# FFN1 with paged decode attention alongside it: timetable period and value window, key ring depth, and head sums split between the vector and scalar engines

A Trainium2 kernel in raw Bass, reviewed for correctness before it was run.

## The reference

~~~python
import math, functools
import jax, jax.numpy as jnp
from jax import lax
import numpy as np
D_MODEL = 1024
BATCH = 1
SEQ = 1024
DEPTH = 1
DEC_BATCH = 8
DEC_SEQ = 1
PAST_LEN = 8192
PAGE_SIZE = 128
MIX_WIDTH = D_MODEL
SB_WIDTH = MIX_WIDTH // 2
SSM_WIDTH = MIX_WIDTH - SB_WIDTH
SB_HEAD_DIM = 64
SB_HEADS = SB_WIDTH // SB_HEAD_DIM
SB_BIAS_INIT = -8.0
SSM_GROUP = 16
SSM_GROUPS = SSM_WIDTH // SSM_GROUP
SSM_STATE = 64
D_FF = 2816
N_MEM = 256
X_HEADS = 4
X_HEAD_DIM = D_MODEL // X_HEADS
Q_BLOCK = 128
EPS = 1e-6
DT_MIN = 0.001
DT_MAX = 0.1
A_RE_CLIP = -1e-4
kernel_name = 'hymba_stickbreak_s5_macaron_step'
F32 = jnp.float32
def rmsnorm(x, g):
    xf = x.astype(F32)
    y = xf * lax.rsqrt(jnp.mean(xf * xf, axis=-1, keepdims=True) + EPS)
    return (y * g.astype(F32)).astype(x.dtype)
def half_ffn(x, g, w_gate, w_up, w_down):
    h = rmsnorm(x, g)
    return x + 0.5 * ((jax.nn.silu(h @ w_gate) * (h @ w_up)) @ w_down)
def sb_weights(z, q_pos, k_pos):
    mask = k_pos[None, :] < q_pos[:, None]
    log_keep = jnp.where(mask, jax.nn.log_sigmoid(-z), 0.0)
    after = lax.cumsum(log_keep, axis=z.ndim - 1, reverse=True) - log_keep
    return jnp.where(mask, jnp.exp(jax.nn.log_sigmoid(z) + after), 0.0)
def sb_prompt(q, k, v, bias):
    b, l, h, d = q.shape
    nb = l // Q_BLOCK
    scale = d ** -0.5
    k_pos = jnp.arange(l)
    bias_f = bias.astype(F32)[None, :, None, None]
    qb = q.reshape(b, nb, Q_BLOCK, h, d).transpose(1, 0, 2, 3, 4)
    qpos = jnp.arange(l).reshape(nb, Q_BLOCK)
    def block(args):
        q_blk, q_p = args
        z = jnp.einsum('bqhd,bkhd->bhqk', q_blk, k).astype(F32) * scale + bias_f
        w = sb_weights(z, q_p, k_pos)
        return jnp.einsum('bhqk,bkhd->bqhd', w.astype(v.dtype), v)
    o = lax.map(block, (qb, qpos))
    return o.transpose(1, 0, 2, 3, 4).reshape(b, l, h * d)
def sb_sample(q, k_new, v_new, bias, k_past, v_past):
    b, l, h, d = q.shape
    past = k_past.shape[1]
    scale = d ** -0.5
    q_pos = past + jnp.arange(l)
    k_pos = jnp.arange(past + l)
    bias_f = bias.astype(F32)[None, :, None, None]
    z = jnp.concatenate([jnp.einsum('bqhd,bkhd->bhqk', q, k_past),
                         jnp.einsum('bqhd,bkhd->bhqk', q, k_new)], axis=-1).astype(F32) * scale + bias_f
    w = sb_weights(z, q_pos, k_pos).astype(v_new.dtype)
    o = (jnp.einsum('bhqk,bkhd->bqhd', w[..., :past], v_past)
         + jnp.einsum('bhqk,bkhd->bqhd', w[..., past:], v_new))
    return o.reshape(b, l, h * d)
def s5_discretize(a_re, a_im, log_dt, b_re, b_im):
    dt = jnp.exp(log_dt.astype(F32))[:, None]
    lam_re = jnp.minimum(a_re.astype(F32), A_RE_CLIP)
    lam_im = a_im.astype(F32)
    mag = jnp.exp(lam_re * dt)
    ab_re = mag * jnp.cos(lam_im * dt)
    ab_im = mag * jnp.sin(lam_im * dt)
    den = lam_re * lam_re + lam_im * lam_im
    nr = ab_re - 1.0
    f_re = (nr * lam_re + ab_im * lam_im) / den
    f_im = (ab_im * lam_re - nr * lam_im) / den
    br = b_re.astype(F32)
    bi = b_im.astype(F32)
    bb_re = f_re[..., None] * br - f_im[..., None] * bi
    bb_im = f_re[..., None] * bi + f_im[..., None] * br
    return ab_re, ab_im, bb_re, bb_im
def _complex_affine_combine(e1, e2):
    a1r, a1i, b1r, b1i = e1
    a2r, a2i, b2r, b2i = e2
    return (a2r * a1r - a2i * a1i, a2r * a1i + a2i * a1r,
            a2r * b1r - a2i * b1i + b2r, a2r * b1i + a2i * b1r + b2i)
def s5_mix(u, s0_re, s0_im, a_re, a_im, log_dt, b_re, b_im, c_re, c_im, d_skip, w_glu, b_glu):
    bsz, l, _ = u.shape
    uf = u.astype(F32)
    ug = uf.reshape(bsz, l, SSM_GROUPS, SSM_GROUP)
    ab_re, ab_im, bb_re, bb_im = s5_discretize(a_re, a_im, log_dt, b_re, b_im)
    bu_re = jnp.einsum('blgc,gpc->blgp', ug, bb_re)
    bu_im = jnp.einsum('blgc,gpc->blgp', ug, bb_im)
    a_r = jnp.broadcast_to(ab_re, bu_re.shape)
    a_i = jnp.broadcast_to(ab_im, bu_im.shape)
    p_re, p_im, s_re, s_im = lax.associative_scan(
        _complex_affine_combine, (a_r, a_i, bu_re, bu_im), axis=1)
    if s0_re is not None:
        s0r = s0_re.astype(F32)[:, None]
        s0i = s0_im.astype(F32)[:, None]
        s_re, s_im = (s_re + p_re * s0r - p_im * s0i,
                      s_im + p_re * s0i + p_im * s0r)
    y = (jnp.einsum('blgp,gcp->blgc', s_re, c_re.astype(F32))
         - jnp.einsum('blgp,gcp->blgc', s_im, c_im.astype(F32)))
    y = y.reshape(bsz, l, SSM_WIDTH) + d_skip.astype(F32) * uf
    g = jax.nn.gelu(y)
    out = g * jax.nn.sigmoid(g @ w_glu.astype(F32) + b_glu.astype(F32))
    return out.astype(u.dtype), s_re[:, -1], s_im[:, -1]
def memory_kv(mem, g_mem, w_xk, w_xv):
    b, m, _ = mem.shape
    hm = rmsnorm(mem, g_mem)
    return ((hm @ w_xk).reshape(b, m, X_HEADS, X_HEAD_DIM),
            (hm @ w_xv).reshape(b, m, X_HEADS, X_HEAD_DIM))
def cross_attend(h, w_xq, w_xo, mem_k, mem_v):
    b, l, _ = h.shape
    q = (h @ w_xq).reshape(b, l, X_HEADS, X_HEAD_DIM)
    s = jnp.einsum('blhd,bmhd->bhlm', q, mem_k).astype(F32) * (X_HEAD_DIM ** -0.5)
    p = jax.nn.softmax(s, axis=-1).astype(mem_v.dtype)
    o = jnp.einsum('bhlm,bmhd->blhd', p, mem_v).reshape(b, l, D_MODEL)
    return o @ w_xo
def layer_step(x, lp, sb_fn, s0_re, s0_im, mem_k, mem_v):
    b, l, _ = x.shape
    x = half_ffn(x, lp['g_ffn1'], lp['w_ffn1_gate'], lp['w_ffn1_up'], lp['w_ffn1_down'])
    h = rmsnorm(x, lp['g_mix'])
    proj = h @ lp['w_in']
    q, k, v, u = jnp.split(proj, [SB_WIDTH, 2 * SB_WIDTH, 3 * SB_WIDTH], axis=-1)
    q = q.reshape(b, l, SB_HEADS, SB_HEAD_DIM)
    k = k.reshape(b, l, SB_HEADS, SB_HEAD_DIM)
    v = v.reshape(b, l, SB_HEADS, SB_HEAD_DIM)
    o_sb = sb_fn(q, k, v, lp['sb_bias'])
    o_ssm, s_re, s_im = s5_mix(u, s0_re, s0_im, lp['ssm_a_re'], lp['ssm_a_im'], lp['ssm_log_dt'],
                               lp['ssm_b_re'], lp['ssm_b_im'], lp['ssm_c_re'], lp['ssm_c_im'],
                               lp['ssm_d'], lp['w_glu'], lp['b_glu'])
    mixed = jnp.concatenate([rmsnorm(o_sb, lp['g_sb_out']), rmsnorm(o_ssm, lp['g_ssm_out'])], axis=-1)
    x = x + mixed @ lp['w_out']
    x = x + cross_attend(rmsnorm(x, lp['g_xattn']), lp['w_xq'], lp['w_xo'], mem_k, mem_v)
    x = half_ffn(x, lp['g_ffn2'], lp['w_ffn2_gate'], lp['w_ffn2_up'], lp['w_ffn2_down'])
    return x, k, v, s_re, s_im
def setup_inputs(seed: int = 0) -> dict:
    key = jax.random.key(seed)
    ks = iter(jax.random.split(key, 48))
    def nrm(shape, scale):
        return jax.random.normal(next(ks), shape, F32) * scale
    def gain(shape):
        return 1.0 + 0.02 * jax.random.normal(next(ks), shape, F32)
    L = DEPTH
    n_pages = PAST_LEN // PAGE_SIZE
    n_used = DEC_BATCH * n_pages
    n_pool = n_used + max(1, n_used // 4)
    dm = D_MODEL ** -0.5
    inp = {}
    inp['x_prompt'] = nrm((BATCH, SEQ, D_MODEL), 1.0)
    inp['x_sample'] = nrm((DEC_BATCH, DEC_SEQ, D_MODEL), 1.0)
    inp['cache_k'] = nrm((L, n_pool, PAGE_SIZE, SB_HEADS, SB_HEAD_DIM), 1.0)
    inp['cache_v'] = nrm((L, n_pool, PAGE_SIZE, SB_HEADS, SB_HEAD_DIM), 1.0)
    inp['state_ssm_re'] = nrm((L, DEC_BATCH, SSM_GROUPS, SSM_STATE), 0.5)
    inp['state_ssm_im'] = nrm((L, DEC_BATCH, SSM_GROUPS, SSM_STATE), 0.5)
    inp['cache_mem_k'] = nrm((L, DEC_BATCH, N_MEM, X_HEADS, X_HEAD_DIM), 1.0)
    inp['cache_mem_v'] = nrm((L, DEC_BATCH, N_MEM, X_HEADS, X_HEAD_DIM), 1.0)
    inp['page_table'] = jax.random.permutation(next(ks), n_pool)[:n_used].reshape(
        DEC_BATCH, n_pages).astype(jnp.int32)
    inp['mem_prompt'] = nrm((BATCH, N_MEM, D_MODEL), 1.0)
    inp['g_ffn1'] = gain((L, D_MODEL))
    inp['w_ffn1_gate'] = nrm((L, D_MODEL, D_FF), dm)
    inp['w_ffn1_up'] = nrm((L, D_MODEL, D_FF), dm)
    inp['w_ffn1_down'] = nrm((L, D_FF, D_MODEL), D_FF ** -0.5)
    inp['g_mix'] = gain((L, D_MODEL))
    inp['w_in'] = nrm((L, D_MODEL, 3 * SB_WIDTH + SSM_WIDTH), dm)
    inp['sb_bias'] = SB_BIAS_INIT + nrm((L, SB_HEADS), 0.1)
    inp['ssm_a_re'] = -0.5 + nrm((L, SSM_GROUPS, SSM_STATE), 0.01)
    inp['ssm_a_im'] = (jnp.pi * jnp.arange(SSM_STATE, dtype=F32))[None, None, :] + nrm(
        (L, SSM_GROUPS, SSM_STATE), 0.01)
    inp['ssm_log_dt'] = jax.random.uniform(next(ks), (L, SSM_GROUPS), F32,
                                           math.log(DT_MIN), math.log(DT_MAX))
    inp['ssm_b_re'] = nrm((L, SSM_GROUPS, SSM_STATE, SSM_GROUP), (2 * SSM_GROUP) ** -0.5)
    inp['ssm_b_im'] = nrm((L, SSM_GROUPS, SSM_STATE, SSM_GROUP), (2 * SSM_GROUP) ** -0.5)
    inp['ssm_c_re'] = nrm((L, SSM_GROUPS, SSM_GROUP, SSM_STATE), (2 * SSM_STATE) ** -0.5)
    inp['ssm_c_im'] = nrm((L, SSM_GROUPS, SSM_GROUP, SSM_STATE), (2 * SSM_STATE) ** -0.5)
    inp['ssm_d'] = nrm((L, SSM_WIDTH), 1.0)
    inp['w_glu'] = nrm((L, SSM_WIDTH, SSM_WIDTH), SSM_WIDTH ** -0.5)
    inp['b_glu'] = nrm((L, SSM_WIDTH), 0.01)
    inp['g_sb_out'] = gain((L, SB_WIDTH))
    inp['g_ssm_out'] = gain((L, SSM_WIDTH))
    inp['w_out'] = nrm((L, MIX_WIDTH, D_MODEL), MIX_WIDTH ** -0.5)
    inp['g_xattn'] = gain((L, D_MODEL))
    inp['g_mem'] = gain((L, D_MODEL))
    inp['w_xq'] = nrm((L, D_MODEL, D_MODEL), dm)
    inp['w_xk'] = nrm((L, D_MODEL, D_MODEL), dm)
    inp['w_xv'] = nrm((L, D_MODEL, D_MODEL), dm)
    inp['w_xo'] = nrm((L, D_MODEL, D_MODEL), dm)
    inp['g_ffn2'] = gain((L, D_MODEL))
    inp['w_ffn2_gate'] = nrm((L, D_MODEL, D_FF), dm)
    inp['w_ffn2_up'] = nrm((L, D_MODEL, D_FF), dm)
    inp['w_ffn2_down'] = nrm((L, D_FF, D_MODEL), D_FF ** -0.5)
    inp['g_final'] = gain((D_MODEL,))
    return inp
def reference(x_prompt, x_sample, cache_k, cache_v, state_ssm_re, state_ssm_im,
              cache_mem_k, cache_mem_v, page_table, mem_prompt,
              g_ffn1, w_ffn1_gate, w_ffn1_up, w_ffn1_down, g_mix, w_in, sb_bias,
              ssm_a_re, ssm_a_im, ssm_log_dt, ssm_b_re, ssm_b_im, ssm_c_re, ssm_c_im,
              ssm_d, w_glu, b_glu, g_sb_out, g_ssm_out, w_out,
              g_xattn, g_mem, w_xq, w_xk, w_xv, w_xo,
              g_ffn2, w_ffn2_gate, w_ffn2_up, w_ffn2_down, g_final):
    dec_b = page_table.shape[0]
    yp, ys = x_prompt, x_sample
    kp_l, vp_l, ks_l, vs_l = [], [], [], []
    srp_l, sip_l, srs_l, sis_l = [], [], [], []
    mkp_l, mvp_l = [], []
    for l in range(DEPTH):
        lp = dict(g_ffn1=g_ffn1[l], w_ffn1_gate=w_ffn1_gate[l], w_ffn1_up=w_ffn1_up[l],
                  w_ffn1_down=w_ffn1_down[l], g_mix=g_mix[l], w_in=w_in[l], sb_bias=sb_bias[l],
                  ssm_a_re=ssm_a_re[l], ssm_a_im=ssm_a_im[l], ssm_log_dt=ssm_log_dt[l],
                  ssm_b_re=ssm_b_re[l], ssm_b_im=ssm_b_im[l], ssm_c_re=ssm_c_re[l],
                  ssm_c_im=ssm_c_im[l], ssm_d=ssm_d[l], w_glu=w_glu[l], b_glu=b_glu[l],
                  g_sb_out=g_sb_out[l], g_ssm_out=g_ssm_out[l], w_out=w_out[l],
                  g_xattn=g_xattn[l], w_xq=w_xq[l], w_xo=w_xo[l],
                  g_ffn2=g_ffn2[l], w_ffn2_gate=w_ffn2_gate[l], w_ffn2_up=w_ffn2_up[l],
                  w_ffn2_down=w_ffn2_down[l])
        mk_p, mv_p = memory_kv(mem_prompt, g_mem[l], w_xk[l], w_xv[l])
        yp, kp, vp, srp, sip = layer_step(yp, lp, sb_prompt, None, None, mk_p, mv_p)
        k_past = cache_k[l][page_table].reshape(dec_b, -1, SB_HEADS, SB_HEAD_DIM)
        v_past = cache_v[l][page_table].reshape(dec_b, -1, SB_HEADS, SB_HEAD_DIM)
        sb_fn = functools.partial(sb_sample, k_past=k_past, v_past=v_past)
        ys, ksm, vsm, srs, sis = layer_step(ys, lp, sb_fn, state_ssm_re[l], state_ssm_im[l],
                                            cache_mem_k[l], cache_mem_v[l])
        kp_l.append(kp); vp_l.append(vp); ks_l.append(ksm); vs_l.append(vsm)
        srp_l.append(srp); sip_l.append(sip); srs_l.append(srs); sis_l.append(sis)
        mkp_l.append(mk_p); mvp_l.append(mv_p)
    y_prompt = rmsnorm(yp, g_final)
    y_sample = rmsnorm(ys, g_final)
    return (y_prompt, y_sample,
            jnp.stack(kp_l), jnp.stack(vp_l), jnp.stack(ks_l), jnp.stack(vs_l),
            jnp.stack(srp_l), jnp.stack(sip_l), jnp.stack(srs_l), jnp.stack(sis_l),
            jnp.stack(mkp_l), jnp.stack(mvp_l))
_drawn_inputs = setup_inputs
def setup_inputs(seed=0):
    import zlib
    import numpy as np
    out = dict(_drawn_inputs(seed))
    spreads = {}
    factors = {'g_ffn1': 5.635,
     'g_mix': 2.701,
     'ssm_a_re': 58.089,
     'b_glu': 37.161,
     'g_sb_out': 96.24,
     'g_ssm_out': 84.588,
     'g_xattn': 44.762,
     'g_mem': 8.319,
     'g_ffn2': 24.536}
    for name, (base, spread) in spreads.items():
        noise = np.random.default_rng([zlib.crc32(name.encode()), seed]).standard_normal(out[name].shape)
        drawn = base * np.exp(spread * noise) if base else spread * noise
        out[name] = __import__('jax').numpy.asarray(drawn.astype(out[name].dtype))
    for name, factor in factors.items():
        out[name] = (out[name] * factor).astype(out[name].dtype)
    return out
~~~

## The kernel before

This version passed the check below.

Parts that the change does not touch are left out, as marked.

~~~python
import math
from contextlib import ExitStack
import concourse.bass as bass
from concourse import mybir
from concourse.alu_op_type import AluOpType as ALU
F32 = mybir.dt.float32
F32R = mybir.dt.float32r
I32 = mybir.dt.int32
ACT = mybir.ActivationFunctionType
AX = mybir.AxisListType
ds = bass.ds
P = 128
EPS = 1e-6
KD = 8
NP = 1024
NS = 8
NT = NP + NS
D = 1024
FF = 2816
RAW_RING = 2
W_RING = 3
PROMPT_TILES = [(0, 512), (512, 512)]
ALL_TILES = [(0, 344), (344, 344), (688, 344)]
PI2_MID = 0.0019350051879882812
PI2_LOW = 2 * math.pi - 6.28125 - PI2_MID
PI_BELOW = 3.1415925
class Stream:
# ... lines 28 to 32 left out
    def credits_dve(self, dve):
        dve.sem_inc(self.lo_done, RAW_RING)
    def load(self, eng, n, c, src, shape=None):
        eng.wait_ge(self.lo_done, n + 1)
        dst = self.k.raw[:, c % RAW_RING, 0:self.width]
        if shape:
            dst = dst.rearrange("p (k m) -> p k m", k=shape)
        eng.dma_start(dst, src).then_inc(self.landed[c % RAW_RING], 16)
    def hi(self, act, n, c, turn, free=None, used=None):
        act.wait_ge(self.landed[c % RAW_RING], turn * 16)
# ... lines 43 to 49 left out
    def ready(self, pe, n):
        pe.wait_ge(self.lo_done, n + 1 + RAW_RING)
def each_unit(eng, count, body):
    full = count // 6
    if full > 1:
        with eng.Fori(0, full) as i:
            for c in range(6):
                body(i * 6 + c, c, i * 3 + (c // 2 + 1))
# ... lines 58 to 60 left out
    for n in range(full * 6, count):
        body(n, n % 6, n // 2 + 1)
def three_passes(pe, out, whi, wlo, rhi, rlo, first, last):
    pe.matmul(out, whi, rhi, start=first, stop=False)
    pe.matmul(out, whi, rlo, start=False, stop=False)
    return pe.matmul(out, wlo, rhi, start=False, stop=last)
class Norm:
    def __init__(self, k, name, tiles, src, blocks, gain, hi, lo, square, tmp, root, aux, banks, first=None):
# ... lines 69 to 73 left out
    def act(self, act):
        B = self.blocks
# ... lines 76 to 101 left out
    def pe(self, pe):
        B = self.blocks
# ... lines 104 to 108 left out
    def dve(self, v):
        B = self.blocks
# ... lines 111 to 143 left out
class Late:
# ... lines 145 to 149 left out
    def at(self, m):
        t, k = divmod(m, KD)
        return (t, k) + tuple(self.tiles[t])
    def count(self):
        return len(self.tiles) * KD
    def hi(self, act, m):
        t, k, t0, n = self.at(m)
# ... lines 157 to 204 left out
    def inverse_rms(self, t):
        t0, n = self.tiles[t]
        return self.root[:, t0:t0 + n]
class Project:
    def __init__(self, k, name, count, src, hi, lo, tiles, banks, blocks=KD, late=None):
# ... lines 210 to 215 left out
    def bank(self, c, t):
        return self.banks[(c * len(self.tiles) + t) % len(self.banks)]
    def units(self, eng, body):
        if self.late:
            for n in range(self.count):
                body(n, n % 6, n // 2 + 1)
        else:
            each_unit(eng, self.count, body)
    def sp(self, sp):
        self.units(sp, lambda n, c, turn: self.w.load(sp, n, c, self.src(n, c, turn - 1), self.blocks))
    def credits_dve(self, v):
        self.w.credits_dve(v)
    def credits_drain(self, eng):
        eng.sem_inc(self.drained, len(self.banks))
    def act(self, act, drain=None, ahead=True):
        T = len(self.tiles)
# ... lines 232 to 244 left out
    def act_ahead(self, act):
        if not self.late:
            for n in range(3):
                self.w.hi(act, n, n, n // 2 + 1)
            return
        for m in range(self.late.count()):
            self.late.hi(act, m)
# ... lines 252 to 258 left out
    def dve_ahead(self, v):
        if not self.late:
            for n in range(3):
                self.w.lo(v, n, n)
            return
        for m in range(self.late.count()):
            self.late.lo(v, m)
# ... lines 266 to 270 left out
    def dve(self, v, drain=None, ahead=True):
        T = len(self.tiles)
# ... lines 273 to 281 left out
        if ahead:
            self.dve_ahead(v)
        self.units(v, step)
    def pe(self, pe):
        T = len(self.tiles)
        pe.sem_inc(self.summed, W_RING * T)
        def step(n, c, turn):
            self.w.ready(pe, n)
            for t, (t0, size) in enumerate(self.tiles):
                pe.wait_ge(self.drained, n * T + (t + 1))
                for k in range(self.blocks):
                    if self.late and n == 0:
                        self.late.operand(pe, t, k)
                    i = three_passes(pe, self.k.ps[self.bank(c, t)][:, 0:size],
                                     self.k.whi[c % 3][:, k * P:(k + 1) * P], self.k.wlo[c % 3][:, k * P:(k + 1) * P],
                                     self.hi_[:, k, t0:t0 + size], self.lo_[:, k, t0:t0 + size], k == 0,
                                     k == self.blocks - 1)
                i.then_inc(self.summed, 1)
                if self.late and n == 1:
                    self.late.sums(pe, t)
        self.units(pe, step)
class Timetable:
    PER_GROUP = 12
    TICKS = 132
    PERIOD = 14
    CHUNKS = 32
    QUADS = 16
    V_TICKS = 12
    KEEP, SOFT, SUMS, LATER, TRI, LOGW, WEIGH, VALUES = range(1, 9)
    OWN = COLUMNS = VALUES + V_TICKS
    STORE = OWN + 1
    def chunks(self, t):
        span = NS * self.PERIOD
        return range(min(t, span) * NS * self.CHUNKS // span, min(t + 1, span) * NS * self.CHUNKS // span)
    def sample(self, t, after):
        b, rest = divmod(t - after + 1, self.PERIOD)
        return b - 1 if rest == 0 and 1 <= b <= NS else None
    def quads(self, t):
        b, at = divmod(t - self.VALUES - (self.PERIOD - 1), self.PERIOD)
        if not (0 <= b < NS and at < self.V_TICKS):
            return range(0)
        return range(b * self.QUADS + at * self.QUADS // self.V_TICKS,
                     b * self.QUADS + (at + 1) * self.QUADS // self.V_TICKS)
    def quads_before(self, t):
        return sum(len(self.quads(x)) for x in range(t))
class Decode:
    PAGES = 64
    KC = 2
    KR = 4
    VR = 8
    def __init__(self, k, name):
        self.k, a = k, k.a
        self.keys = a["cache_k"].rearrange("g p n -> p g n")
        self.values = a["cache_v"].rearrange("g p n -> p g n")
        self.kt = k.at(f"{name}_kt", [P, self.KR, self.KC * 512])
        self.vt = k.at(f"{name}_vt", [P, self.VR, 512])
        self.q = k.at(f"{name}_q", [P, 512])
        self.z = k.at(f"{name}_z", [P, 512])
        self.zb = k.at(f"{name}_zb", [P, 512])
        self.e = k.at(f"{name}_e", [P, 512])
        self.w = k.at(f"{name}_w", [P, 512])
        self.mask = k.at(f"{name}_mask", [P, 512])
        self.own = k.at(f"{name}_own", [P, 512])
        self.later_sb = self.own
        self.tri = k.at(f"{name}_tri", [P, P])
        self.bias = k.at(f"{name}_bias", [P, NS])
        self.pages = k.at(f"{name}_pages", [1, NS * self.PAGES], I32)
        self.tables_in = k.sem(f"{name}_tables_in")
        self.consts = k.sem(f"{name}_consts")
        self.q_in = k.sem(f"{name}_q_in")
        self.k_in = [k.sem(f"{name}_k_in{r}") for r in range(self.KR)]
        self.v_in = [k.sem(f"{name}_v_in{r}") for r in range(self.VR)]
        self.k_times_q = k.sem(f"{name}_k_times_q")
        self.scored = k.sem(f"{name}_scored")
        self.biased = k.sem(f"{name}_biased")
        self.kept = k.sem(f"{name}_kept")
        self.softplus_done = k.sem(f"{name}_softplus")
        self.sums = k.sem(f"{name}_sums")
        self.later = k.sem(f"{name}_later")
        self.within = k.sem(f"{name}_within")
        self.logw = k.sem(f"{name}_logw")
        self.weighted = k.sem(f"{name}_w_done")
        self.v_used = k.sem(f"{name}_v_used")
        self.own_done = k.sem(f"{name}_own_done")
        self.columns_done = k.sem(f"{name}_columns")
        self.stored = k.sem(f"{name}_stored")
    def load_tables(self, sp):
        sp.dma_start(self.pages[:, :], self.k.a["page_table"].rearrange("b g -> (b g)").rearrange("(a n) -> a n", a=1)).then_inc(self.tables_in, 16)
        sp.dma_start(self.bias[:, :], self.k.a["sb_bias"].rearrange("(a n) -> a n", a=1).to_broadcast([P, NS])).then_inc(self.tables_in, 16)
        sp.wait_ge(self.tables_in, 32)
    def load_k(self, sp, n):
        b, c = divmod(n, 32)
        if n >= self.KR:
            sp.wait_ge(self.scored, n - self.KR + 1)
        if c == 0:
            if b:
                sp.wait_ge(self.k_times_q, n)
            sp.dma_start(self.q[:, :], self.k.qs_dram[b:b + 1, :].to_broadcast([P, 512])).then_inc(self.q_in, 16)
        for j in range(self.KC):
            at = b * self.PAGES + c * self.KC + j
            page = sp.value_load(self.pages[0:1, at:at + 1], min_val=0, max_val=639)
            sp.dma_start(self.kt[:, n % self.KR, j * 512:(j + 1) * 512], self.keys[:, ds(page, 1), :]).then_inc(self.k_in[n % self.KR], 16)
    def prepare(self, pool):
        pool.memset(self.tri[:, :], 1.0).then_inc(self.consts, 1)
        pool.memset(self.mask[:, :], 1.0).then_inc(self.consts, 1)
        pool.wait_ge(self.consts, 2)
        pool.affine_select(out=self.tri[:, :], in_=self.tri[:, :], compare_op=ALU.is_ge, fill=0.0, base=0,
                           pattern=[[-1, P]], channel_multiplier=1).then_inc(self.consts, 1)
        for c in range(4):
            rows = self.mask[32 * c:32 * c + 32, :]
            pool.wait_ge(self.consts, 3 + 2 * c)
            pool.affine_select(out=rows, in_=rows, compare_op=ALU.is_ge, fill=0.0, base=512 * c,
                               pattern=[[1, 512]], channel_multiplier=-64).then_inc(self.consts, 1)
            pool.wait_ge(self.consts, 4 + 2 * c)
            pool.affine_select(out=rows, in_=rows, compare_op=ALU.is_ge, fill=0.0, base=63 - 512 * c,
                               pattern=[[-1, 512]], channel_multiplier=64).then_inc(self.consts, 1)
        pool.wait_ge(self.consts, 11)
        pool.wait_ge(self.tables_in, 32)
    def load_v(self, pool, n):
        if n >= self.VR:
            pool.wait_ge(self.v_used, n // 4 - self.VR // 4 + 1)
        page = pool.value_load(self.pages[0:1, n:n + 1], min_val=0, max_val=639)
        pool.dma_start(self.vt[:, n % self.VR], self.values[:, ds(page, 1), :]).then_inc(self.v_in[n % self.VR], 16)
    def score(self, v, n):
        b, c = divmod(n, 32)
        r = n % self.KR
        keys = self.kt[:, r].rearrange("p (a n) -> p a n", a=self.KC)
        q = self.q[:, :].rearrange("p (a n) -> p a n", a=1).to_broadcast([P, self.KC, 512])
        if c == 0:
            v.wait_ge(self.q_in, b * 16 + 16)
            if b:
                v.wait_ge(self.biased, b)
        v.wait_ge(self.k_in[r], (n // self.KR + 1) * 32)
        v.tensor_tensor(keys, keys, q, ALU.mult).then_inc(self.k_times_q, 1)
    def score_heads(self, v, n):
        c, r = n % 32, n % self.KR
        v.wait_ge(self.k_times_q, n + 1)
        v.tensor_reduce(self.z[:, c * 16:(c + 1) * 16], self.kt[:, r].rearrange("p (h d) -> p h d", d=64), AX.X,
                        ALU.add).then_inc(self.scored, 1)
    def add_bias(self, v, b):
        v.wait_ge(self.scored, b * 32 + 32)
        if b:
            v.wait_ge(self.weighted, b)
        view = lambda t: t[:, :].rearrange("p (g h) -> p g h", h=NS)
        v.scalar_tensor_tensor(out=view(self.zb), in0=view(self.z), scalar=0.125,
                               in1=self.bias[:, :].rearrange("p (a h) -> p a h", a=1).to_broadcast([P, self.PAGES, NS]),
                               op0=ALU.mult, op1=ALU.add).then_inc(self.biased, 1)
    def softplus(self, v, b):
        v.wait_ge(self.kept, b * 3 + 3)
        v.scalar_tensor_tensor(out=self.e[:, :], in0=self.zb[:, :], scalar=0.0, in1=self.e[:, :], op0=ALU.max,
                               op1=ALU.add).then_inc(self.softplus_done, 1)
    def later_pages(self, v, b):
        v.wait_ge(self.sums, b + 1)
        if b >= 2:
            v.wait_ge(self.columns_done, b - 1)
        last = 8 * (self.PAGES - 1)
        v.memset(self.later_sb[:, last:], 0.0).then_inc(self.later, 1)
        for h in range(NS):
            v.tensor_tensor_scan(self.later_sb[:, last - 8 + h::-8], self.k.ones[:, 0:self.PAGES - 1],
                                 self.k.ps[7][:, last + h:8 + h - 1:-8] if h else self.k.ps[7][:, last:7:-8],
                                 0.0, ALU.mult, ALU.add).then_inc(self.later, 1)
    def log_weights(self, v, b):
        v.wait_ge(self.within, b + 1)
        v.tensor_tensor(self.zb[:, :], self.zb[:, :], self.k.ps[7][:, :], ALU.subtract).then_inc(self.logw, 1)
        v.wait_ge(self.logw, b * 2 + 1)
# ... lines 447 to 501 left out
class Kernel:
# ... lines 503 to 507 left out
    def sem(self, name):
        return self.nc.alloc_semaphore(name=name)
    def at(self, name, shape, dt=F32):
# ... lines 511 to 514 left out
        self.cursor += (size + 31) // 32 * 32
        return t
    def persistent(self):
        nc = self.nc
# ... lines 519 to 529 left out
        self.psum = self.ctx.enter_context(nc.psum_tensor("banks", [P, 8 * 512], F32))
# ... lines 531 to 533 left out
        scratch = lambda name, shape: nc.dram_tensor(name, shape, F32).ap()
# ... lines 535 to 539 left out
        self.qs_dram = nc.dram_tensor("qs_scratch", [NS, 512], F32).ap()
        self.xq_dram = nc.dram_tensor("xq_scratch", [NS, D], F32).ap()
        self.us_dram = nc.dram_tensor("us_scratch", [NS, 512], F32).ap()
    def samples_ahead(self):
        nc, a, o, ps, place = self.nc, self.a, self.o, self.ps, self.place
        CH, RING, NFF, FB = 256, 5, FF // 256, FF // P
        T, L, C, G = 16, 8, 16, 32
        SAMPLES = KD * NS
# ... lines 548 to 594 left out
        TURNED, SUMS = small(1)[:, 0:SAMPLES], small(0)[:, 0:NS]
        BANKS_IN = (3, 4, 0, 1)
        KERNELS = lambda c: range(4 * (c - 9), 4 * (c - 8)) if 9 <= c < 11 else ()
        TURNS = lambda n: range(4 * n, 4 * n + 4) if n < 2 else ()
# ... lines 599 to 617 left out
        def wide_view(n):
            k = 2 if DOWN0 <= n < IN0 else 8
            return wide[:, n % RING].rearrange("p (k m) -> p k m", k=k)
        GAINS = ["g_ffn1", "g_mix", "g_xattn", "g_mem", "g_ffn2", "g_final"]
        with nc.Block() as block:
# ... lines 623 to 677 left out
            def _(act):
# ... lines 679 to 703 left out
                def squares(tb):
                    act.wait_ge(xp_in[tb % 4], 16 * (tb // 4 + 1))
                    for h in range(2):
# ... lines 707 to 709 left out
                        act.activation(unused[:, :], xp[:, tb % 4, h * 512:(h + 1) * 512], ACT.Square,
                                       accum_out=ss[:, tb, h:h + 1]).then_inc(q["p_squared"], 1)
                def kernel_taps(i):
                    if i == 0:
# ... lines 714 to 774 left out
            def _(v):
# ... lines 776 to 940 left out
                def normed(t):
                    part = slice(t * 512, (t + 1) * 512)
                    v.wait_ge(q["p_spread"], t + 1)
                    for k in range(KD + 1):
                        m = t * KD + k
                        if k < KD:
                            if m >= 2:
                                v.wait_ge(q["p_lo"], m - 1)
                            v.scalar_tensor_tensor(out=scaled[:, m % 2], in0=self.xT[:, k, part], scalar=self.gains[:, 0, k:k + 1],
                                                   in1=ps[t], op0=ALU.mult, op1=ALU.mult).then_inc(q["p_scaled"], 1)
                        if k:
                            v.wait_ge(q["p_hi"], m)
                            if m == 1:
                                v.wait_ge(q["stored_kernels"], 48)
                            v.tensor_tensor(self.hlo[:, k - 1, part], scaled[:, (m - 1) % 2], self.hhi[:, k - 1, part].bitcast(F32),
                                            ALU.subtract).then_inc(q["p_lo"], 1)
                normed(0)
# ... lines 958 to 964 left out
            def _(pe):
                mm = pe.matmul
                def begin(item):
                    n = at[item]
                    if n >= 2:
                        pe.wait_ge(q["taken"], n - 1)
                    return bank_of(item)
                def sums(j):
                    pe.wait_ge(q["squared"], j + 1)
# ... lines 974 to 1087 left out
    def ffn1(self):
# ... lines 1089 to 1091 left out
        T, N, GROUPS, DOWNS, DR = 2, NP, FF // 256, 2 * KD, 2
        plan = Timetable()
        hhi, hlo = self.hhi, self.hlo
        self.cursor += 2 * 4 * KD * N
# ... lines 1096 to 1099 left out
        GATE, UP, DOWN = (0, 1), (2, 3), (4, 5)
# ... lines 1101 to 1110 left out
        def weight_unit(n):
            i, c = divmod(n, 6)
            if c < 4:
                return (gate, up)[c % 2].rearrange("(k p) n -> p k n", p=P)[:, :, i * 256 + c // 2 * P:i * 256 + (c // 2 + 1) * P], 8
            return down.rearrange("(b p) n -> p b n", p=P)[:, i * 2 + c - 4:i * 2 + c - 3, :], 1
        def split_in(t):
            i, at = divmod(t, plan.PER_GROUP)
            if at == 0:
                return [i * 6 + 1, i * 6 + 2] if i else [2]
            n = {2: 3, 4: 4, 6: 5, 8: 6}.get(at)
            return [] if n is None or i * 6 + n >= GROUPS * 6 else [i * 6 + n]
        ticks = range(plan.TICKS)
        with nc.Block() as block:
            @block.sync
            def _(sp):
# ... lines 1126 to 1130 left out
                for n in range(4):
                    load(n)
                for n in range(d.KR):
                    d.load_k(sp, n)
                for t in ticks:
                    for n in split_in(t):
                        load(n + RAW_RING)
                    for n in plan.chunks(t):
                        if n + d.KR < NS * plan.CHUNKS:
                            d.load_k(sp, n + d.KR)
            @block.gpsimd
            def _(pool):
                d.prepare(pool)
                begun = 0
                for t in ticks:
                    until = min(4 * plan.quads_before(t) + d.VR, NS * d.PAGES)
                    for n in range(begun, until if t >= plan.PERIOD + 2 else 0):
                        d.load_v(pool, n)
                        begun = n + 1
            @block.scalar
            def _(act):
# ... lines 1152 to 1165 left out
                def beside(t):
                    if (b := plan.sample(t, plan.KEEP)) is not None:
                        d.log_keep(act, b)
                    if (b := plan.sample(t, plan.WEIGH)) is not None:
                        d.weights(act, b)
                    if (b := plan.sample(t, plan.STORE)) is not None:
                        d.store(act, b)
                for t in ticks:
                    i, at = divmod(t, plan.PER_GROUP)
                    base = i * (2 * T)
                    if at == 0:
                        if i:
                            hi(i * 6 + 1, down_ps, i * DOWNS + 1)
                        hi(i * 6 + 2, down_ps, i * DOWNS + 1)
                    elif at == 1:
                        silu_tile(i, 0, 0)
                    elif at == 2:
                        silu_tile(i, 0, 1)
                        hi(i * 6 + 3, gate_ps, base + T)
                    elif at == 3:
                        g_hi_tile(i, 0, 0)
                    elif at == 4:
                        g_hi_tile(i, 0, 1)
                        hi(i * 6 + 4, up_ps, base + T)
                    elif at == 5:
                        silu_tile(i, 1, 0)
                    elif at == 6:
                        silu_tile(i, 1, 1)
                        hi(i * 6 + 5, gate_ps, base + 2 * T)
                    elif at == 7:
                        g_hi_tile(i, 1, 0)
                    elif at == 8:
                        hi(i * 6 + 6, up_ps, base + 2 * T)
                        g_hi_tile(i, 1, 1)
                    beside(t)
                for t in range(plan.TICKS, plan.TICKS + plan.PERIOD):
                    beside(t)
            @block.vector
            def _(v):
                w.credits_dve(v)
                v.sem_inc(g_done, T)
                v.sem_inc(g_lo, T)
                v.sem_inc(drained, DR)
                w.lo(v, 0, 0)
                w.lo(v, 1, 1)
                def g_tile(i, f, t):
                    v.wait_ge(up_ps, i * (2 * T) + (f * T + t + 1))
                    v.wait_ge(silu, i * (2 * T) + (f * T + t + 1 + T))
                    v.wait_ge(g_lo, i * (2 * T) + (f * T + t + 1))
                    v.tensor_tensor(gt[:, t], sg[:, t], ps[UP[t]], ALU.mult).then_inc(g_done, 1)
                def g_lo_tile(i, f, t):
                    v.wait_ge(g_hi, i * (2 * T) + (f * T + t + 1))
                    part = slice(t * 512, (t + 1) * 512)
                    v.tensor_tensor(glo[:, f, part], gt[:, t], ghi[:, f, part].bitcast(F32), ALU.subtract).then_inc(g_lo, 1)
                def beside(t):
                    if (b := plan.sample(t, plan.SOFT)) is not None:
                        d.softplus(v, b)
                    if (b := plan.sample(t, plan.LATER)) is not None:
                        d.later_pages(v, b)
                    if (b := plan.sample(t, plan.LOGW)) is not None:
                        d.log_weights(v, b)
                    if (b := plan.sample(t, plan.OWN)) is not None:
                        d.own_heads(v, b)
                def drain(i, m):
                    tile, k = divmod(m, KD)
                    x = self.xT[:, k, tile * 512:(tile + 1) * 512]
                    v.wait_ge(down_ps, i * DOWNS + (m + 2))
                    v.scalar_tensor_tensor(out=x, in0=ps[DOWN[m % DR]], scalar=0.5, in1=x, op0=ALU.mult,
                                           op1=ALU.add).then_inc(drained, 1)
                for t in ticks:
                    i, at = divmod(t, plan.PER_GROUP)
                    chunks = iter(plan.chunks(t))
                    tiles_down = iter(range(4 * (at - 8), 4 * (at - 7)) if at >= 8 else ())
                    def drain_next():
                        m = next(tiles_down, None)
                        if m is not None:
                            drain(i, m)
                    def score_next():
                        n = next(chunks, None)
                        if n is not None:
                            d.score(v, n)
                            drain_next()
                            d.score_heads(v, n)
                            drain_next()
                    if at in (3, 4):
                        g_tile(i, 0, at - 3)
                    elif at in (7, 8):
                        g_tile(i, 1, at - 7)
                    for n in split_in(t):
                        w.lo(v, n, n % 6)
                    beside(t)
                    score_next()
                    if at in (4, 5):
                        g_lo_tile(i, 0, at - 4)
                    elif at in (7, 8):
                        g_lo_tile(i, 1, at - 7)
                    score_next()
                    score_next()
                    for m in tiles_down:
                        drain(i, m)
                    if (b := plan.sample(t, 0)) is not None:
                        d.add_bias(v, b)
                for t in range(plan.TICKS, plan.TICKS + plan.PERIOD):
                    beside(t)
            @block.tensor
            def _(pe):
                pe.sem_inc(down_ps, 1)
                def unit_tile(i, c, t):
# ... lines 1274 to 1278 left out
                    for k in range(KD):
                        last = three_passes(pe, ps[bank], self.whi[c % 3][:, k * P:(k + 1) * P],
                                            self.wlo[c % 3][:, k * P:(k + 1) * P], hhi[:, k, t * 512:(t + 1) * 512],
                                            hlo[:, k, t * 512:(t + 1) * 512], k == 0, k == KD - 1)
                    last.then_inc(up_ps if is_up else gate_ps, 1)
                def down_tile(i, m):
                    t, k = divmod(m, KD)
# ... lines 1286 to 1296 left out
                def beside(t):
                    for n in plan.quads(t):
                        d.weigh(pe, n)
                    if (b := plan.sample(t, plan.COLUMNS)) is not None:
                        d.columns(pe, b)
                    if (b := plan.sample(t, plan.SUMS)) is not None:
                        d.page_sums(pe, b)
                    if (b := plan.sample(t, plan.TRI)) is not None:
                        d.within_page(pe, b)
                for t in ticks:
                    i, at = divmod(t, plan.PER_GROUP)
                    if at < 8:
                        unit_tile(i, at // 2, at % 2)
# ... lines 1310 to 1312 left out
                    beside(t)
                for t in range(plan.TICKS, plan.TICKS + plan.PERIOD):
                    beside(t)
    def ffn(self, name, tiles, gate, up, down, gain):
        nc, a, ps = self.nc, self.a, self.ps
        self.cursor = self.arena
        T = len(tiles)
        N = tiles[-1][0] + tiles[-1][1]
        GROUPS = FF // 256
        TILES_DOWN = KD * T
# ... lines 1323 to 1329 left out
        DR = 2
        GATE = list(range(T))
        UP = list(range(T, 2 * T))
        DOWN = [2 * T, 2 * T + 1]
# ... lines 1334 to 1352 left out
        def gate_unit(wt, i, f):
            return wt.rearrange("(k p) n -> p k n", p=P)[:, :, ds(i * 256 + f * P, P)]
        def down_unit(i, f):
            return down.rearrange("(b p) n -> p b n", p=P)[:, ds(i * 2 + f, 1), :]
        def groups(eng, body):
            body(0, False)
            with eng.Fori(1, GROUPS - 1) as i:
                body(i, False)
            body(GROUPS - 1, True)
        with nc.Block() as block:
            @block.sync
            def _(sp):
                def body(i, last):
                    def unit(c, j, e):
                        if j is None or isinstance(j, int) and j > GROUPS - 1:
                            return
                        if c < 4:
                            w.load(sp, j * 6 + c, c, gate_unit((gate, up)[c % 2], j, c // 2), 8)
# ... lines 1371 to 1375 left out
                    for c in range(4):
                        unit(c, nxt, 0) if not last else None
                for c in range(4):
                    w.load(sp, c, c, gate_unit((gate, up)[c % 2], 0, c // 2), 8)
                groups(sp, body)
            @block.gpsimd
            def _(pool):
                pool.sem_inc(added, DR)
                def body(i, last):
                    for m in range(TILES_DOWN):
                        t, k = divmod(m, KD)
# ... lines 1387 to 1392 left out
            def _(act):
# ... lines 1394 to 1409 left out
                def g_his(i, f):
                    for t, (t0, n) in enumerate(tiles):
                        act.wait_ge(g_done, i * (2 * T) + (f * T + t + 1 + T))
                        act.wait_ge(down_ps, i * TILES_DOWN + 1)
                        act.activation(ghi[:, f, t0:t0 + n], gt[:, t, 0:n], ACT.Copy).then_inc(g_hi, 1)
                def body(i, last):
                    if not isinstance(i, int) or i:
                        w.hi(act, i * 6 + 2, 2, i * 3 + 2, down_ps, i * TILES_DOWN + 1)
# ... lines 1418 to 1423 left out
                    g_his(i, 1)
                    if not last:
                        w.hi(act, i * 6 + 6, 0, i * 3 + 4, up_ps, i * (2 * T) + 2 * T)
                    for m in range(TILES_DOWN):
# ... lines 1428 to 1430 left out
                        act.activation(dt_[:, m % DR, 0:n], ps[DOWN[m % 2]][:, 0:n], ACT.Copy,
                                       scale=0.5).then_inc(drained, 1)
                    if not last:
                        w.hi(act, i * 6 + 7, 1, i * 3 + 4, down_ps, i * TILES_DOWN + (TILES_DOWN + 1))
                groups(act, body)
            @block.vector
            def _(v):
# ... lines 1438 to 1456 left out
                def gs(i, f):
# ... lines 1458 to 1465 left out
                    for t, (t0, n) in enumerate(tiles):
                        v.wait_ge(g_hi, i * (2 * T) + (f * T + t + 1))
                        v.tensor_tensor(glo[:, f, t0:t0 + n], gt[:, t, 0:n], ghi[:, f, t0:t0 + n].bitcast(F32),
                                        ALU.subtract).then_inc(g_lo, 1)
                def body(i, last):
                    if not isinstance(i, int) or i:
                        w.lo(v, i * 6 + 2, 2)
# ... lines 1473 to 1478 left out
                    gs(i, 1)
                    if not last:
                        w.lo(v, i * 6 + 6, 0)
                        w.lo(v, i * 6 + 7, 1)
                groups(v, body)
            @block.tensor
            def _(pe):
                pe.sem_inc(down_ps, 1)
                def unit(i, c):
                    f, is_up = divmod(c, 2)
                    w.ready(pe, i * 6 + c)
                    for t, (t0, n) in enumerate(tiles):
                        pe.wait_ge(up_r if is_up else gate_r, i * (2 * T) + (f * T + t + 1))
                        bank = (UP if is_up else GATE)[t]
                        for k in range(KD):
                            if isinstance(i, int) and i == 0 and c == 0:
                                late.operand(pe, t, k)
                            last = three_passes(pe, ps[bank][:, 0:n], self.whi[c % 3][:, k * P:(k + 1) * P],
                                                self.wlo[c % 3][:, k * P:(k + 1) * P], hhi[:, k, t0:t0 + n],
                                                hlo[:, k, t0:t0 + n], k == 0, k == KD - 1)
                        last.then_inc(up_ps if is_up else gate_ps, 1)
                        if isinstance(i, int) and i == 0 and c == 1:
                            late.sums(pe, t)
                def body(i, last):
                    for c in range(4):
                        unit(i, c)
# ... lines 1505 to 1550 left out
    def attention(self):
# ... lines 1552 to 1554 left out
        PAIRS, BLOCKS, HALF = 4, 8, 512
        STEPS = PAIRS * BLOCKS
        SLOTS = 3
        EDGE = NP
# ... lines 1559 to 1567 left out
        MASKED = -1e30
        names = ("bias_in", "signed", "consts", "edges", "z_ps", "kept", "chance", "scanned", "weighted", "turned", "taken",
                 "k_rows", "v_rows", "pv", "out_sb")
        S = {n: self.sem(f"at_{n}") for n in names}
        stores = [self.sem(f"at_stores{r}") for r in range(2)]
        def chunks(s):
            n = (s % BLOCKS + 1) * P
            return [(n0, min(n, n0 + HALF)) for n0 in range(0, n, HALF)]
# ... lines 1576 to 1588 left out
        with nc.Block() as block:
# ... lines 1590 to 1679 left out
            def _(pe):
# ... lines 1681 to 1696 left out
                def turn(item):
                    n = number[item]
                    if n >= 2:
# ... lines 1700 to 1702 left out
                        else:
                            pe.wait_ge(S["taken"], sum(x[0] == "turn" for x in items[:n - 1]))
                    if item[0] == "rows":
                        _, j, which, half = item
# ... lines 1707 to 1717 left out
                def values(s):
# ... lines 1719 to 1721 left out
                    if j and qb % 4 == 0:
                        pe.wait_ge(S["out_sb"], 2 * (j - 1) + qb // 4 + 1)
                    pe.wait_ge(S["taken"], sum(x[0] == "turn" for x in items[:number[of_step(s)[-1]] + 1]))
                    for kb in range(qb + 1):
                        for h in range(2):
# ... lines 1727 to 1744 left out
    def ssm(self):
        nc, a, o, ps = self.nc, self.a, self.o, self.ps
        T, L, C, G = 16, 8, 16, 32
        XW, SW = P + 40, P + 1
        place = self.place
        rot = [place(f"s_rot{i}", [P, T, P], 8 * i) for i in range(2)]
        U = place("s_U", [P, G, L, C], 16)
# ... lines 1752 to 1763 left out
        X = place("s_X", [P, G, XW], 0, ring=True)
        t = [place(f"s_t{i}", [P, T * P], at) for i, at in enumerate((16, 24, 48, 56))]
        S = [place("s_S0", [P, T, SW], 33), place("s_S1", [P, T, SW], 22, ring=True)]
# ... lines 1767 to 1782 left out
        with nc.Block() as block:
# ... lines 1784 to 1812 left out
            def _(act):
                glu.credits_drain(act)
                def take(kind, i, out, in_, func=ACT.Copy, last=True, **kw):
                    act.wait_ge(q["quad"], kinds[kind] + i + 1)
                    ins = act.activation(out, in_, func, **kw)
# ... lines 1818 to 1992 left out
    def memory(self):
        nc, a, o, ps = self.nc, self.a, self.o, self.ps
        NM = 256
# ... lines 1996 to 2147 left out
    def cross(self):
        nc, a, ps, place = self.nc, self.a, self.ps, self.place
        GR, HEADS, NM, SCALE = 8, 4, 256, 1.0 / 16
# ... lines 2151 to 2170 left out
        with nc.Block() as block:
# ... lines 2172 to 2211 left out
            def _(act):
# ... lines 2213 to 2236 left out
                act.activation(sp_[:, :], ps[0][0:32, 0:NM], ACT.Exp, bias=smx[:, 0:1], scale=SCALE,
                               accum_out=smx[:, 1:2]).then_inc(q["s_exp"], 1)
                act.wait_ge(q["columns"], 1)
                act.activation(self.xhi[:, :, NP:NT], ps[4][:, 0:KD * NS].rearrange("p (k m) -> p k m", k=KD), ACT.Copy).then_inc(q["o_hi"], 1)
# ... lines 2241 to 2397 left out
_INS = ["x_prompt", "x_sample", "cache_k", "cache_v", "state_ssm_re", "state_ssm_im", "cache_mem_k", "cache_mem_v",
# ... lines 2399 to 2402 left out
_OUTS = [("y_prompt", (1024, 1024), (1, 1024, 1024)), ("y_sample", (8, 1024), (8, 1, 1024)),
# ... lines 2404 to 2408 left out
_SHAPES = {"x_prompt": (1024, 1024), "x_sample": (8, 1024), "cache_k": (640, 128, 512), "cache_v": (640, 128, 512),
# ... lines 2410 to 2414 left out
def kernel(**inputs):
# ... lines 2416 to 2421 left out
    for name in _INS:
        x = _np.ascontiguousarray(inputs[name]).reshape(_shape(name, _np.asarray(inputs[name])))
        arrays[f"in_{name}_dram"] = x
        a[name] = nc.dram_tensor(f"in_{name}_dram", x.shape, _mybir.dt.from_np(x.dtype), kind="ExternalInput").ap()
    for name, shape, _ in _OUTS:
        o[name] = nc.dram_tensor(f"out_{name}_dram", shape, F32, kind="ExternalOutput").ap()
# ... lines 2428 to 2431 left out
~~~

## The change

The vector engine carries most of the decode attention that runs beside the first FFN, so a third of the per-head key sums move to the scalar engine as `ACT.Copy` with `accum_out`. Separate semaphores count the sums of each engine, and the key ring grows to five slots so that loads stay ahead. Each sample is given 15 ticks instead of 14, and its value pages are weighed over 13 ticks instead of 12, which spreads the added work more evenly.

~~~diff
--- before.py
+++ after.py
@@ -302,12 +302,13 @@
         self.units(pe, step)
 class Timetable:
     PER_GROUP = 12
     TICKS = 132
-    PERIOD = 14
+    PERIOD = 15
     CHUNKS = 32
     QUADS = 16
-    V_TICKS = 12
+    V_TICKS = 13
+    WEIGHED_HERE = 8
     KEEP, SOFT, SUMS, LATER, TRI, LOGW, WEIGH, VALUES = range(1, 9)
     OWN = COLUMNS = VALUES + V_TICKS
     STORE = OWN + 1
     def chunks(self, t):
@@ -326,10 +327,17 @@
         return sum(len(self.quads(x)) for x in range(t))
 class Decode:
     PAGES = 64
     KC = 2
-    KR = 4
+    KR = 5
     VR = 8
+    @staticmethod
+    def on_act(n):
+        return n % 3 == 2
+    def sums_before(self, n, on_act):
+        return sum(self.on_act(m) == on_act for m in range(n))
+    def wait_scored(self, eng, n):
+        eng.wait_ge(self.scored_act if self.on_act(n) else self.scored, self.sums_before(n + 1, self.on_act(n)))
     def __init__(self, k, name):
         self.k, a = k, k.a
         self.keys = a["cache_k"].rearrange("g p n -> p g n")
         self.values = a["cache_v"].rearrange("g p n -> p g n")
@@ -352,8 +360,9 @@
         self.k_in = [k.sem(f"{name}_k_in{r}") for r in range(self.KR)]
         self.v_in = [k.sem(f"{name}_v_in{r}") for r in range(self.VR)]
         self.k_times_q = k.sem(f"{name}_k_times_q")
         self.scored = k.sem(f"{name}_scored")
+        self.scored_act = k.sem(f"{name}_scored_act")
         self.biased = k.sem(f"{name}_biased")
         self.kept = k.sem(f"{name}_kept")
         self.softplus_done = k.sem(f"{name}_softplus")
         self.sums = k.sem(f"{name}_sums")
@@ -371,9 +380,9 @@
         sp.wait_ge(self.tables_in, 32)
     def load_k(self, sp, n):
         b, c = divmod(n, 32)
         if n >= self.KR:
-            sp.wait_ge(self.scored, n - self.KR + 1)
+            self.wait_scored(sp, n - self.KR)
         if c == 0:
             if b:
                 sp.wait_ge(self.k_times_q, n)
             sp.dma_start(self.q[:, :], self.k.qs_dram[b:b + 1, :].to_broadcast([P, 512])).then_inc(self.q_in, 16)
@@ -417,10 +426,18 @@
         c, r = n % 32, n % self.KR
         v.wait_ge(self.k_times_q, n + 1)
         v.tensor_reduce(self.z[:, c * 16:(c + 1) * 16], self.kt[:, r].rearrange("p (h d) -> p h d", d=64), AX.X,
                         ALU.add).then_inc(self.scored, 1)
+    def score_heads_act(self, act, n):
+        c, r = n % 32, n % self.KR
+        act.wait_ge(self.k_times_q, n + 1)
+        for h in range(16):
+            part = self.kt[:, r, h * 64:(h + 1) * 64]
+            i = act.activation(part, part, ACT.Copy, accum_out=self.z[:, c * 16 + h:c * 16 + h + 1])
+        i.then_inc(self.scored_act, 1)
     def add_bias(self, v, b):
-        v.wait_ge(self.scored, b * 32 + 32)
+        for last in (b * 32 + 29, b * 32 + 30, b * 32 + 31):
+            self.wait_scored(v, last)
         if b:
             v.wait_ge(self.weighted, b)
         view = lambda t: t[:, :].rearrange("p (g h) -> p g h", h=NS)
         v.scalar_tensor_tensor(out=view(self.zb), in0=view(self.z), scalar=0.125,
@@ -1197,8 +1214,11 @@
                     elif at == 8:
                         hi(i * 6 + 6, up_ps, base + 2 * T)
                         g_hi_tile(i, 1, 1)
                     beside(t)
+                    for n in plan.chunks(t):
+                        if d.on_act(n):
+                            d.score_heads_act(act, n)
                 for t in range(plan.TICKS, plan.TICKS + plan.PERIOD):
                     beside(t)
             @block.vector
             def _(v):
@@ -1244,9 +1264,10 @@
                         n = next(chunks, None)
                         if n is not None:
                             d.score(v, n)
                             drain_next()
-                            d.score_heads(v, n)
+                            if not d.on_act(n):
+                                d.score_heads(v, n)
                             drain_next()
                     if at in (3, 4):
                         g_tile(i, 0, at - 3)
                     elif at in (7, 8):
~~~

## The check

The check is the build for the chip, then a run in the instruction-level simulator with its race detector on. The run must end, and the outputs must be finite and agree with the reference within bounds. The ways it can end:

A. it passes
B. a data race: two accesses to the same memory (SBUF, PSUM or DRAM) that nothing orders, a PSUM bank conflict among them
C. a semaphore race: a wait that different increments can meet, or an increment or clear that is not ordered with a wait and can change what the wait sees
D. deadlock or hang: instructions wait on each other for ever, whether the build finds the cycle, the simulator stops, or the run times out
E. NaN or inf turns up in an output or on the way
F. wrong values: finite, but they differ from the reference by more than the check allows
G. a read of memory that was never written or still holds another tile's data, or an access out of bounds
H. the build refuses the kernel: no space, an operand or instruction that the hardware rules do not allow, or a check of the builder such as low-precision accumulation
I. the chip stops the program with an error

## The review, before the run

**Value loads against the new timetable (least trusted).** `PERIOD` and `V_TICKS` change, but `TICKS = 132` does not, and the pool's load loop is unchanged.
- `quads(t)` divides `t - VALUES - (PERIOD - 1)`, now t − 22, by 15. Sample 7 is therefore weighed at ticks 127 to 139.
- PE handles that, because it runs `beside(t)` through `range(plan.TICKS, plan.TICKS + plan.PERIOD)`, up to tick 146.
- The pool has only `for t in ticks:`, ending at tick 131. There `until = min(4 * plan.quads_before(t) + d.VR, NS * d.PAGES)`.
- `quads_before(131)` counts seven full samples (112) plus at = 0..3 of the last, 4·16//13 = 4, giving 116. So `until` = 464 + 8 = 472.
- Pages 472 to 511 are never issued. No later pool code loads them.
- With the old numbers sample 7 ran at ticks 119 to 130. `quads_before(131)` was 128 and all 512 pages were loaded.

Quads 116 and 117, at tick 131, use pages 464 to 471, which are loaded. Quad 118, at tick 132, needs page 472. The body of `weigh` is not shown, but `v_in[n % VR]` exists to guard that read. Its increment for page 472 never comes, so PE waits for ever. Then `columns(7)`, `own_heads(7)` and `store(7)` cannot proceed, and the block never ends.

**Key ring.** `load_k` increments `k_in[n % KR]` by 32 per chunk, and `score` waits `(n // self.KR + 1) * 32`; both use KR = 5. Reuse of a slot waits for the sum of chunk n − 5 on the engine that made it. Safe.

**Split counts.** `sums_before(n + 1, ...)` counts chunks of the same kind through n, and each engine sums in order. `add_bias` waits for chunks 29, 30 and 31 of the sample. Any three consecutive numbers include exactly one with n % 3 == 2, so both engines' last sums are covered.

**`z` written by two engines.** ACT writes sample b+1 only after `k_times_q` reaches n + 1. DVE issued that multiply after `v.wait_ge(self.biased, b)` at c == 0, so the earlier `add_bias` read is ordered before it. Columns are disjoint between chunks.

**ACT sums.** Sixteen in-place copies cover disjoint parts, and only the last increments `scored_act`. ACT is a strict FIFO queue, so the last completion covers the others. `accum_out` is already used with Square and Exp; with Copy it is new, a small doubt. The order of fp32 summation changes harmlessly.

**Earlier cycles between SP, ACT and DVE.** There are 32/15 chunks per tick, at most 3, and DVE calls `score_next` three times. Chunk n − 5 is at least two ticks before chunk n, so ACT's end-of-tick sum does not wait on the load it releases. At a sample boundary SP waits for chunk 32b − 1 while issuing from chunk 32b − 5, at most two ticks ahead. Weights are loaded two units ahead, which covers the splits in those ticks (the two at `at == 0` included). No cycle found.

**Other phases.** Chunks end at tick 119. `OWN` is 21 and `STORE` 22, so sample 7's store falls at tick 141, inside the tail. `later_sb` shares `own`: `log_weights(b+1)` and `own_heads(b)` still fall on the same tick in the same order, so that reuse is as before.

**Space.** `kt` grows by 4 KiB per partition. A rough sum of weights, `xT`, `hhi`/`hlo`, the FFN tiles and decode tiles gives about 206 to 207 KiB. The Trainium skill's SBUF page gives about 208 KiB usable on trn2. Tight, and the allocator code is hidden. Two more semaphores are also taken. `WEIGHED_HERE` is not used in the code shown.

Chances: A 2%, B 3%, C 1%, D 85%, E 1%, F 1%, G 2%, H 5%, I 0%.

Forecast: D.

## The result

The version deadlocked.

~~~text
DeadlockException: Deadlock detected!
simulate(): machine quiescent with 41 timeline(s) still parked — deadlock:
  core 0 I-18470: parked on SemWait { wait: SyncWait { sync_type: semaphore, id: 129, ant_name: Some("ffn_columns"), wait_mode: sem_ge_imm, wait_value: Some(8), wait_reg: None }, receive_overhead_ns: 8 }
  core 0 I-20298: parked on SemWait { wait: SyncWait { sync_type: semaphore, id: 127, ant_name: Some("ffn_v_used"), wait_mode: sem_ge_imm, wait_value: Some(128), wait_reg: None }, receive_overhead_ns: 11 }
  core 0 I-24858: parked on DeviceAcquire { device: Engine { engine: PE, component: WAIT_STAGE }, role: OTHER, parts: DeviceParts { mask: 65535, mode: 0 } }
  core 0 I-24858: parked on SemWait { wait: SyncWait { sync_type: semaphore, id: 108, ant_name: Some("ffn_v_in0"), wait_mode: sem_ge_imm, wait_value: Some(960), wait_reg: None }, receive_overhead_ns: 29 }
  core 0 I-24860: parked on DeviceAcquire { device: Engine { engine: PE, component: WAIT_STAGE }, role: OTHER, parts: DeviceParts { mask: 65535, mode: 0 } }
  core 0 I-24862: parked on DeviceAcquire { device: Engine { engine: PE, component: WAIT_STAGE }, role: OTHER, parts: DeviceParts { mask: 65535, mode: 0 } }
  core 0 I-24864: parked on DeviceAcquire { device: Engine { engine: PE, component: WAIT_STAGE }, role: OTHER, parts: DeviceParts { mask: 65535, mode: 0 } }
  core 0 I-24866: parked on DeviceAcquire { device: Engine { engine: PE, component: WAIT_STAGE }, role: OTHER, parts: DeviceParts { mask: 65535, mode: 0 } }
  core 0 I-24868: parked on DeviceAcquire { device: Engine { engine: PE, component: WAIT_STAGE }, role: OTHER, parts: DeviceParts { mask: 65535, mode: 0 } }
  core 0 I-24870: parked on DeviceAcquire { device: Engine { engine: PE, component: WAIT_STAGE }, role: OTHER, parts: DeviceParts { mask: 65535, mode: 0 } }
  core 0 I-24872: parked on DeviceAcquire { device: Engine { engine: PE, component: WAIT_STAGE }, role: OTHER, parts: DeviceParts { mask: 65535, mode: 0 } }
  core 0 I-24874: parked on DeviceAcquire { device: Engine { engine: PE, component: ISSUE_QUEUE }, role: OTHER, parts: DeviceParts { mask: 65535, mode: 0 } }
  core 0 I-24944: parked on DeviceAcquire { device: Engine { engine: Activation, component: WAIT_STAGE }, role: OTHER, parts: DeviceParts { mask: 65535, mode: 0 } }
  core 0 I-24954: parked on SemWait { wait: SyncWait { sync_type: semaphore, id: 97, ant_name: Some("barrier_Pool_Activation_PE_DVE_SP_release"), wait_mode: sem_ge_imm, wait_value: Some(1), wait_reg: None }, receive_overhead_ns: 0 }
[cut]
~~~

## The repair

A later version passed the same check. Against the failing version:

~~~diff
--- before.py
+++ after.py
@@ -297,22 +297,22 @@
                                      self.hi_[:, k, t0:t0 + size], self.lo_[:, k, t0:t0 + size], k == 0,
                                      k == self.blocks - 1)
                 i.then_inc(self.summed, 1)
                 if self.late and n == 1:
                     self.late.sums(pe, t)
         self.units(pe, step)
 class Timetable:
     PER_GROUP = 12
     TICKS = 132
-    PERIOD = 15
+    PERIOD = 14
     CHUNKS = 32
     QUADS = 16
-    V_TICKS = 13
+    V_TICKS = 12
     WEIGHED_HERE = 8
     KEEP, SOFT, SUMS, LATER, TRI, LOGW, WEIGH, VALUES = range(1, 9)
     OWN = COLUMNS = VALUES + V_TICKS
     STORE = OWN + 1
     def chunks(self, t):
         span = NS * self.PERIOD
         return range(min(t, span) * NS * self.CHUNKS // span, min(t + 1, span) * NS * self.CHUNKS // span)
     def sample(self, t, after):
         b, rest = divmod(t - after + 1, self.PERIOD)
~~~

## Why

**The fault.** `PERIOD` and `V_TICKS` went up, but `TICKS = 132` and the pool's `for t in ticks:` did not follow.

`quads(t)` divides `t - self.VALUES - (self.PERIOD - 1)` by `PERIOD`. With 15 this is t − 22, so the last sample (b = 7) starts at 7·15 + 22 = 127. With `V_TICKS = 13` it runs to tick 139.

- **The pool stops at tick 131.** `quads_before(131)` counts 7·16 = 112 quads of earlier samples. Ticks 127 to 130 add 4·16//13 = 4, which makes 116. So `until` is 4·116 + 8 = 472, and the last page issued is 471. Pages 472 to 511 have no load anywhere.
- **PE goes on.** After `for t in ticks:` its second loop, `range(plan.TICKS, plan.TICKS + plan.PERIOD)`, starts at tick 132. There at = 5, so the quad is 112 + 5·16//13 = 118, which begins with page 4·118 = 472.

**The message.** `load_v` signals `v_in[n % self.VR]` by 16 for each page. Page 472 falls in slot 472 % 8 = 0 and would be that slot's 60th load, bringing it to 60·16 = 960. The tool shows exactly that: `"ffn_v_in0"` with `wait_value: Some(960)`.

The waiter stands in PE's tail loop. The only instruction that could satisfy it would come after the end of the pool's loop, and it was never emitted. This is a missing increment, not a cycle.

The other waits follow from it. `"ffn_v_used"` at 128 is the total of 8·16 quads, and `"ffn_columns"` at 8 is the last sample. Neither is reached once PE stops. A further line is parked on the release of a barrier that names all five engines. The remaining PE lines shown are queued in its wait stage and issue queue.

**The repair.** It restores `PERIOD = 14` and `V_TICKS = 12`. The last sample then runs at ticks 119 to 130, `quads_before(131)` is 128, and `until` is min(520, 512) = 512. Every page is issued, so this cures the fault.

For the page count alone, `PERIOD` is the deciding line:
- `PERIOD = 15` with `V_TICKS = 12` gives 117 quads before tick 131 and `until` = 476, still short (not run).
- `PERIOD = 14` with `V_TICKS = 13` gives 126 quads and `until` = 512 (not run). That mixture moves `OWN` against `LOGW`, so nothing shown says it is otherwise sound.

Another cure that keeps the longer period would run the pool's loop to `plan.TICKS + plan.PERIOD`. At tick 139 `until` reaches 512 there (not run).

**Unrelated lines.** `KR = 5`, `on_act`, `wait_scored`, `scored_act`, `score_heads_act` and `WEIGHED_HERE` are not touched by the repair, and the version with them passed.

**Not settled.** The bodies of `weigh`, `columns` and `store` are left out, so which engine holds each downstream wait is not shown. Nor is it shown whether a 15-tick period would pass everything else once all pages are loaded.

## On a chip

It would hang on a chip as well: PE would wait for a DMA completion that no instruction produces. This rests on the code, and on the Trainium skill's page on debugging hangs, which lists unsatisfiable semaphore waits among the causes of kernel hangs and describes the execute timeout that follows.

## The review in hindsight

The review was right, down to the page. The deciding step was to compare two loop ends: "PE handles that, because it runs `beside(t)` through `range(plan.TICKS, plan.TICKS + plan.PERIOD)`", against "The pool has only `for t in ticks:`, ending at tick 131."

It then counted `until` = 472 and named quad 118 at tick 132 as the first to starve. The reported wait of 960 on `ffn_v_in0` is page 472's completion under the 16-per-load count.

`weigh` was not printed, so the review inferred its wait from the purpose of `v_in[n % VR]`, and said so. The run confirmed that inference. Its doubts about SBUF space for the fifth key slot and about `accum_out` with Copy were fair to raise at low weight. The later passing version keeps both.

## What to carry to other kernels

When a schedule constant stretches, recompute the last tick of every producer and every consumer, and compare each with the loop that emits it. Here the consumer had a drain loop past the main one and the producer had none. Count the total loads issued against the total consumed: 472 against 512 shows the fault before any run. When reading such a deadlock, divide the wait value by the increment per load to find which load of that ring slot the waiter needs; that count and the slot give the item, here (60 − 1)·8 + 0 = 472. Then check whether any code issues it.
